# Adaptive-norm layer with sparse attention, spatial gating and a gated residual

A Trainium2 kernel in Tile, and a series of changes to it. Each change is traced through the code, then its result is given.

The projections run as a stream of 624 weight tiles of up to two 128-row slices each: `load_w` fetches three tiles ahead by DMA, `split` makes F32R high and low halves on ScalarE, VectorE and GpSimd, and `multiply` accumulates their products in PSUM. Each visit's result is read two tiles after its last tile, the last visit's after the loop. Side work (modulation, indexer, top-64 mask, attention, spatial mixing, output gates) is written as Python generators in `beside`, which `tick` advances by a credit per tile. Small products go through `misc()` and the two-slot PSUM tag `ms`; their reads wait in `pending` and are issued by `flush()` or by later `misc()` calls. Tracked accesses to tiles and the slot counts of the pools order the engines.

## The inputs

The reference program's inputs, by name, type and shape:

~~~text
x: float32 [1, 256, 4096]
c: float32 [1, 4096]
w_ada: float32 [1, 4096, 12288]
b_ada: float32 [1, 12288]
norm_g: float32 [1, 4096]
w_in: float32 [1, 4096, 15520]
ln_v_g: float32 [1, 2048]
ln_v_b: float32 [1, 2048]
w_s: float32 [1, 16, 128, 128]
b_s: float32 [1, 16, 128]
q_norm_g: float32 [1, 128]
k_norm_g: float32 [1, 128]
rel_bias: float32 [32, 16]
out_norm_a_g: float32 [1, 2048]
out_norm_b_g: float32 [1, 2048]
w_out: float32 [1, 4096, 4096]
~~~

## The kernel

This version passes the check below.

~~~python
import math
from contextlib import ExitStack
import concourse.bass as bass
import concourse.tile as tile
from concourse import mybir
from concourse._compat import with_exitstack
from concourse.masks import make_identity
F32 = mybir.dt.float32
F32R = mybir.dt.float32r
AF = mybir.ActivationFunctionType
OP = mybir.AluOpType
AX = mybir.AxisListType
P = 128
NT = 2
D = 4096
KC = D // P
WA = 2048
WB = 2048
O_UA, O_VA, O_GA = 0, 2048, 4096
O_QB, O_KB, O_VB, O_GB = 6144, 8192, 8704, 9216
O_QI, O_KW = 11264, 15360
HEADS, KV, GROUP = 16, 4, 4
IDX_HEADS = 32
TOPK = 64
BUCKETS = 32
MAX_DIST = 128
NB = 384
EPS = 1e-6
FILL = -(2.0 ** 127)
MARK = -1.5 * (2.0 ** 127)
NEG = -1e30
BLOCKS = [4] * 8
WBUFS = 4
LEAD = 9
AHEAD = 3
POOL_EARLY, POOL_REST = 352, 288
@with_exitstack
def layer(ctx, tc, x, c, w_ada, b_ada, norm_g, w_in, ln_v_g, ln_v_b, w_s, b_s, q_norm_g,
          k_norm_g, rel_bias, out_norm_a_g, out_norm_b_g, w_out, onehot, out):
    nc = tc.nc
    PS = bass.MemoryType.PSUM
    cp = ctx.enter_context(tc.tile_pool(name="consts", bufs=1))
    zp = ctx.enter_context(tc.tile_pool(name="z", bufs=1))
    hp = ctx.enter_context(tc.tile_pool(name="h", bufs=1))
    wp = ctx.enter_context(tc.tile_pool(name="w", bufs=WBUFS))
    sp = ctx.enter_context(tc.tile_pool(name="split", bufs=4))
    t4 = ctx.enter_context(tc.tile_pool(name="t4", bufs=5))
    s2 = ctx.enter_context(tc.tile_pool(name="s2", bufs=3))
    tiny = ctx.enter_context(tc.tile_pool(name="tiny", bufs=1))
    mm = ctx.enter_context(tc.tile_pool(name="mm", bufs=2, space=PS))
    ap = ctx.enter_context(tc.tile_pool(name="acc", bufs=1, space=PS))
    ms = ctx.enter_context(tc.tile_pool(name="ms", bufs=2, space=PS))
    dp = ctx.enter_context(tc.tile_pool(name="scratch", bufs=1, space=bass.MemoryType.DRAM))
    pending = []
    small_ones = [0]
    def after(read):
        pending.append(read)
    def flush():
        while pending:
            pending.pop(0)()
    def misc():
        while len(pending) > 1:
            pending.pop(0)()
        small_ones[0] += 1
        return ms.tile([P, 512], F32, name="ms_ps", tag="ms")
    def small(shape, name):
        return tiny.tile(shape, F32, name=name)
    x_t = x[0].rearrange("(n p) d -> p n d", p=P)
    out_t = out[0].rearrange("(n p) d -> p n d", p=P)
    w_in_t = w_in[0].rearrange("(k p) n -> p k n", p=P)
    w_out_t = w_out[0].rearrange("(k p) n -> p k n", p=P)
    w_ada_t = w_ada[0].rearrange("(k p) (s n) -> p k s n", p=P, s=3)
    ssx = small([P, NT, 4], "ssx")
    xs, xT = [], {}
    starts = [sum(BLOCKS[:b]) for b in range(len(BLOCKS))]
    def load_x(i):
        q, n = divmod(i, NT)
        xt = zp.tile([P, 1024], F32, name="xs", tag=("q0", "q1", "v3", "v2", "q3", "q2", "vb", "k")[i])
        nc.sync.dma_start(xt, x_t[:, n, q * 1024:(q + 1) * 1024])
        xs.append(xt)
        junk = t4.tile([P, 1024], F32, name="xjunk", tag="t4")
        nc.scalar.activation(junk, xt, AF.Square, accum_out=ssx[:, n, q:q + 1])
    v1 = s2.tile([P, 512], F32, name="v1", tag="s2")
    v2 = s2.tile([P, 512], F32, name="v2", tag="s2")
    columns = [(v1[0:32, :P], c[0].rearrange("(r k) -> r k", k=P)),
               (v1[32:96, :P], b_ada[0, 0:2 * D].rearrange("(r k) -> r k", k=P)),
               (v1[96:128, :P], norm_g[0].rearrange("(r k) -> r k", k=P)),
               (v2[0:16, :P], out_norm_a_g[0].rearrange("(r k) -> r k", k=P)),
               (v2[16:32, :P], out_norm_b_g[0].rearrange("(r k) -> r k", k=P)),
               (v2[32:48, :P], b_s[0]), (v2[48:49, :P], q_norm_g), (v2[49:50, :P], k_norm_g)]
    for i, (dst, src) in enumerate(columns):
        load_x(i)
        nc.sync.dma_start(dst, src)
    ident = cp.tile([P, P], F32, name="ident")
    make_identity(nc, ident)
    one = cp.tile([P, 1], F32, name="one")
    nc.vector.memset(one, 1.0)
    keep = cp.tile([P, P], F32, name="keep")
    nc.vector.memset(keep, 1.0)
    ones = cp.tile([P, P], F32R, name="ones")
    nc.scalar.activation(ones, keep, AF.Copy)
    nc.gpsimd.affine_select(keep, keep, pattern=[[1, P]], compare_op=OP.is_ge, fill=0.0,
                            base=0, channel_multiplier=-1)
    flip = cp.tile([P, P], F32, name="flip")
    nc.vector.memset(flip, 0.0)
    nc.gpsimd.affine_select(flip, flip, pattern=[[1, P]], compare_op=OP.not_equal, fill=1.0,
                            base=1 - P, channel_multiplier=1)
    mhalf = cp.tile([P, 1], F32, name="mhalf")
    nc.vector.memset(mhalf, -0.5)
    cols1 = cp.tile([P, P], F32, name="cols1")
    tp = misc()
    nc.tensor.transpose(tp[:, :P], v1[:, :P], ident)
    nc.vector.tensor_copy(cols1, tp[:, :P])
    cols2 = cp.tile([P, 50], F32, name="cols2")
    tp = misc()
    nc.tensor.transpose(tp[:, :50], v2[:50, :P], ident[:50, :50])
    nc.vector.tensor_copy(cols2, tp[:, :50])
    csil = cp.tile([P, KC], F32, name="csil")
    nc.scalar.activation(csil, cols1[:, 0:32], AF.Silu)
    b1 = cp.tile([P, KC], F32, name="b1")
    nc.vector.tensor_scalar(b1, cols1[:, 64:96], 1.0, None, op0=OP.add)
    gqk = cp.tile([P, 1], F32, name="gqk")
    nc.vector.tensor_mul(gqk, cols2[:, 48:49], cols2[:, 49:50])
    def rsqrt_mean(dst, ss, n, width, post=None):
        nc.vector.tensor_scalar(dst, ss, 1.0 / width, EPS, op0=OP.mult, op1=OP.add)
        nc.gpsimd.tensor_tensor(dst, dst, mhalf.to_broadcast([P, n]), op=OP.pow)
        if post is not None:
            nc.vector.tensor_scalar(dst, dst, post, None, op0=OP.mult)
    ada_loads = []
    for b_, nk_ in enumerate(BLOCKS):
        if b_:
            per = 4 // nk_
            ada_loads += [(k0, per, 0, 2, starts[b_] * P, nk_ * P) for k0 in range(0, KC, per)]
    ada_loads += [("norm", 1, 0, 1, 512 * g_, 1024) for g_ in range(4)]
    for i_ in range(4):
        ada_loads += [(k0, 1, 2, 1, 1024 * i_, 1024) for k0 in list(range(KC)) + [None]]
    ada_tiles = []
    def load_ada(room=None):
        if ada_loads:
            k0, per, s0, ns, d0, width = ada_loads.pop(0)
            if room:
                wt = zp.tile([P, per, ns, width], F32, name="wa", tag=room)
            else:
                wt = wp.tile([P, per, ns, width], F32, name="wa", tag="wa", bufs=2)
            if k0 == "norm":
                for a, src in enumerate((ln_v_g, ln_v_b)):
                    r = src[0:1, d0:d0 + 512]
                    nc.sync.dma_start(wt[:, 0, 0, a * 512:(a + 1) * 512],
                                      bass.AP(tensor=r.tensor, offset=r.offset, ap=[[0, P], [1, 512]]))
            elif k0 is None:
                nc.sync.dma_start(wt[0:1, 0, 0], b_ada[0:1, 2 * D + d0:2 * D + d0 + width])
            else:
                for kk in range(per):
                    nc.sync.dma_start(wt[:, kk], w_ada_t[:, k0 + kk, s0:s0 + ns, d0:d0 + width])
            ada_tiles.append((wt, room))
    def ada_gemv(ns, width):
        acc = ap.tile([P, 2, 512], F32, name="acc")
        flat = acc.rearrange("p a b -> p (a b)")
        per = 1024 // (ns * width)
        two = per == 2
        for k0 in range(0, KC, per):
            wt, room = ada_tiles.pop(0)
            for kk in range(per):
                k = k0 + kk
                src = wt[:, kk].rearrange("p s w -> p (s w)")
                dst = acc[:, k % 2] if two else flat
                if k < per:
                    nc.vector.tensor_scalar(dst, src, csil[:, k:k + 1], None, op0=OP.mult)
                else:
                    nc.vector.scalar_tensor_tensor(dst, src, csil[:, k:k + 1], dst,
                                                   op0=OP.mult, op1=OP.add)
            if not room:
                load_ada()
            yield
        return acc
    def first_ada():
        w = BLOCKS[0] * P
        acc = ap.tile([P, 2, 512], F32, name="acc")
        nc.vector.memset(acc, 0.0)
        accs = t4.tile([P, 2, 512], F32, name="accs", tag="t4")
        for k in range(KC):
            spare = k % 6 > 1
            wt = wp.tile([P, 2, w], F32, name="wa", tag="raw" if spare else "wa", bufs=WBUFS if spare else 2)
            nc.sync.dma_start(wt, w_ada_t[:, k, 0:2, 0:w])
            i = k // 2
            if k + 1 == KC:
                return accs, acc, wt
            if k % 2 == 0:
                g = 32 * (i % 4)
                for s in range(2):
                    nc.tensor.matmul(acc[g:g + 1, s, :w], csil[:, k:k + 1], wt[:, s], start=i < 4,
                                     stop=i >= KC // 2 - 4)
            elif i == 0:
                nc.vector.tensor_scalar(accs, wt, csil[:, k:k + 1], None, op0=OP.mult)
            else:
                nc.vector.scalar_tensor_tensor(accs, wt, csil[:, k:k + 1], accs, op0=OP.mult, op1=OP.add)
    def end_first_ada(accs, acc, wt):
        half = BLOCKS[0] * P // 2
        for a in (0, half):
            z = accs[:, :, a:a + half]
            nc.vector.scalar_tensor_tensor(z, wt[:, :, a:a + half], csil[:, KC - 1:KC], z, op0=OP.mult, op1=OP.add)
            nc.vector.tensor_add(z, z, acc[:, :, a:a + half])
    def turn_x(b):
        nk = BLOCKS[b]
        if b:
            xT[b] = hp.tile([P, nk, 256], F32, name=f"xT{starts[b]}", tag=f"hl{starts[b]}")
        else:
            xT[b] = zp.tile([P, nk, 256], F32, name="xT0", tag="qi5")
        tp = mm.tile([P, 2, 512], F32, name="x_ps", tag="mm").rearrange("p a b -> p (a b)")
        for j in range(nk):
            q, k = divmod(starts[b] + j, 8)
            for n in range(NT):
                nc.tensor.transpose(tp[:, j * 256 + n * P:j * 256 + (n + 1) * P],
                                    xs[2 * q + n][:, k * P:(k + 1) * P], ident)
        dst = xT[b].rearrange("p a b -> p (a b)")
        if b % 2:
            nc.vector.tensor_copy(dst, tp[:, :nk * 256])
        else:
            nc.scalar.activation(dst, tp[:, :nk * 256], AF.Copy)
    def finish_x():
        rx = small([P, NT], "rx")
        nc.vector.tensor_reduce(rx, ssx, AX.X, OP.add)
        rsqrt_mean(rx, rx, NT, float(D))
        for i in range(8):
            r = rx[:, i % NT:i % NT + 1]
            if i % 2 == 0:
                nc.vector.tensor_scalar(xs[i], xs[i], r, None, op0=OP.mult)
            else:
                nc.scalar.mul(xs[i], xs[i], r)
        turn_x(0)
    h_hi, h_lo, h_both = {}, {}, {}
    def sum_mods(b, accs):
        nk = BLOCKS[b]
        mp = misc()
        for s in range(2):
            for j in range(nk):
                nc.tensor.matmul(mp[:, s * nk + j:s * nk + j + 1], accs[:, s, j * P:(j + 1) * P],
                                 one, start=True, stop=True)
        return mp
    def mods(b, mp):
        k0, nk = starts[b], BLOCKS[b]
        md = tiny.tile([P, 2, 4], F32, name="md", tag="md", bufs=2)
        nc.vector.tensor_add(md[:, 0, :nk], mp[:, 0:nk], cols1[:, 32 + k0:32 + k0 + nk])
        nc.vector.tensor_add(md[:, 1, :nk], mp[:, nk:2 * nk], b1[:, k0:k0 + nk])
        nc.vector.tensor_mul(md[:, 1, :nk], md[:, 1, :nk], cols1[:, 96 + k0:96 + k0 + nk])
        return md
    def modulate(b, md, j, dst):
        for i in (j, j + 1):
            nc.scalar.activation(dst[:, i - j], xT[b][:, i], AF.Identity, scale=md[:, 1, i:i + 1],
                                 bias=md[:, 0, i:i + 1])
    def side_by_side(b, hts):
        both = s2.tile([P, BLOCKS[b], 2, 64], F32R, name="both", tag="s2")
        for i, ht in enumerate(hts):
            j = slice(2 * i, 2 * i + 2)
            nc.scalar.activation(both[:, j, 0], ht[:, :, 64:P], AF.Copy)
            nc.vector.tensor_sub(both[:, j, 1], ht[:, :, 64:P], both[:, j, 0].bitcast(F32))
        for j in range(BLOCKS[b]):
            h_both[starts[b] + j] = both[:, j].rearrange("p a b -> p (a b)")
    def keep_h(b, hh, hl):
        for j in range(BLOCKS[b]):
            h_hi[starts[b] + j] = hh[:, j]
            h_lo[starts[b] + j] = hl[:, j]
    def first_h(sums):
        end_first_ada(*sums)
        accs, nk = sums[0], BLOCKS[0]
        mps = []
        for j in range(0, nk, 2):
            mp = misc()
            for s in range(2):
                for i in range(2):
                    nc.tensor.matmul(mp[:, 2 * s + i:2 * s + i + 1], accs[:, s, (j + i) * P:(j + i + 1) * P],
                                     one, start=True, stop=True)
            mps.append(mp)
        pool_cols[0] = 512
        split(0)
        split(1)
        pool_cols[0] = POOL_EARLY
        hh = hp.tile([P, nk, 256], F32R, name="hh0")
        hts = []
        md = tiny.tile([P, 2, 4], F32, name="md", tag="md", bufs=2)
        hl = hp.tile([P, nk, 256], F32R, name="hl0", tag="hl0")
        for j, mp in zip(range(0, nk, 2), mps):
            c = slice(j, j + 2)
            nc.vector.tensor_add(md[:, 1, c], mp[:, 2:4], b1[:, c])
            nc.vector.tensor_mul(md[:, 1, c], md[:, 1, c], cols1[:, 96 + j:98 + j])
            nc.vector.tensor_add(md[:, 0, c], mp[:, 0:2], cols1[:, 32 + j:34 + j])
            modulate(0, md, j, hh[:, c])
            hts.append(s2.tile([P, 2, 256], F32, name="ht", tag="s2"))
            for i in (j, j + 1):
                nc.vector.tensor_scalar(hts[-1][:, i - j], xT[0][:, i], md[:, 1, i:i + 1], md[:, 0, i:i + 1],
                                        op0=OP.mult, op1=OP.add)
            nc.vector.tensor_sub(hl[:, c], hts[-1], hh[:, c].bitcast(F32))
        keep_h(0, hh, hl)
        return hts
    def all_h():
        for b in range(1, len(BLOCKS)):
            acc = yield from ada_gemv(2, BLOCKS[b] * P)
            accs = t4.tile([P, 2, 512], F32, name="accs", tag="t4")
            nc.scalar.activation(accs, acc, AF.Copy)
            later(7, make_h(b, accs), 7)
            yield
    def make_h(b, accs):
        k0, nk = starts[b], BLOCKS[b]
        mp = sum_mods(b, accs)
        box = []
        after(lambda: box.append(mods(b, mp)))
        yield
        if not box:
            flush()
        md = box[0]
        hh = hp.tile([P, nk, 256], F32R, name=f"hh{k0}")
        hts, hl = [], None
        for j in range(0, nk, 2):
            modulate(b, md, j, hh[:, j:j + 2])
            yield
            hts.append(s2.tile([P, 2, 256], F32, name="ht", tag="s2"))
            modulate(b, md, j, hts[-1])
            yield
        hl = hp.tile([P, nk, 256], F32R, name=f"hl{k0}", tag=f"hl{k0}")
        for j in range(0, nk, 2):
            nc.gpsimd.tensor_sub(hl[:, j], hts[j // 2][:, 0], hh[:, j].bitcast(F32))
            nc.vector.tensor_sub(hl[:, j + 1], hts[j // 2][:, 1], hh[:, j + 1].bitcast(F32))
            if j + 2 == nk:
                h_both.clear()
                side_by_side(b, hts)
                keep_h(b, hh, hl)
            yield
    beside = []
    pool_cols = [POOL_EARLY]
    def later(steps, gen, tiles, after=0, first=False):
        b = [gen, steps / tiles, -after * steps / tiles]
        beside.insert(0, b) if first else beside.append(b)
        return b
    def tick():
        small_ones[0] = 0
        for b in list(beside):
            b[2] += b[1]
        for b in list(beside):
            if small_ones[0] > 1:
                break
            again = False
            while b[2] >= 1.0:
                b[2] -= 1.0
                if again:
                    flush()
                again = True
                if next(b[0], "end") == "end":
                    beside.remove(b)
                    break
    def finish(*which):
        for b in which or list(beside):
            flush()
            for _ in b[0]:
                flush()
            if b in beside:
                beside.remove(b)
    visits = []
    stream = []
    def visit(src, parts, ks, c0, w, read, packed=False, before=None):
        v = dict(src=src, parts=parts, ks=ks, c0=c0, w=w, read=read, packed=packed, before=before)
        visits.append(v)
        for i in range(0, len(ks), 2):
            stream.append((v, i))
    raws = {}
    def load_w(t):
        if t >= len(stream) or t in raws:
            return
        v, i = stream[t]
        nk, w, c0 = min(2, len(v["ks"]) - i), v["w"], v["c0"]
        raw = wp.tile([P, 2, 512], F32, name="raw")
        raw = raw[:, :nk]
        nc.sync.dma_start(raw[:, :, :w], v["src"][:, v["ks"][i]:v["ks"][i] + nk, c0:c0 + w])
        raws[t] = raw
    halves = {}
    def split(t):
        raw, w = raws.pop(t), stream[t][0]["w"]
        nk = raw.shape[1]
        hi = [sp.tile([P, 512], F32R, name="whi") for _ in range(nk)]
        lo = [sp.tile([P, 512], F32R, name="wlo") for _ in range(nk)]
        for kk in range(nk):
            nc.scalar.activation(hi[kk][:, :w], raw[:, kk, :w], AF.Copy)
        left = nk * pool_cols[0] * w // 1024 * 2
        for kk in range(nk):
            cut = w - min(left, w)
            left -= w - cut
            if cut:
                nc.vector.tensor_sub(lo[kk][:, :cut], raw[:, kk, :cut], hi[kk][:, :cut].bitcast(F32))
            if cut < w:
                nc.gpsimd.tensor_sub(lo[kk][:, cut:w], raw[:, kk, cut:w], hi[kk][:, cut:w].bitcast(F32))
        halves[t] = hi, lo
    def multiply(t):
        v, i = stream[t]
        hi, lo = halves.pop(t)
        if i == 0:
            if v is visits[-1]:
                v["ps"] = [misc() for _ in range(NT)]
            else:
                both = mm.tile([P, NT, 512], F32, name="mm_ps", tag="mm")
                v["all"], v["ps"] = both, [both[:, n] for n in range(NT)]
        (ah, al), w, ks = v["parts"], v["w"], v["ks"][i:i + len(hi)]
        def half(a, k, n):
            return a[k][:, n * P:(n + 1) * P]
        todo = []
        for k, b in zip(ks, hi):
            if v["packed"]:
                todo += [(0, h_both[k], b), (1, half(ah, k, 1), b), (1, half(al, k, 1), b)]
            else:
                todo += [(n, half(a, k, n), b) for a in (ah, al) for n in range(NT)]
        for k, b in zip(ks, lo):
            todo += [(n, h_both[k] if v["packed"] and n == 0 else half(ah, k, n), b) for n in range(NT)]
        if t + 1 == len(stream):
            todo.sort(key=lambda x: x[0])
        ends = {n: max(j for j, x in enumerate(todo) if x[0] == n) for n in range(NT)}
        begun = set() if i == 0 else {0, 1}
        for j, (n, a, b) in enumerate(todo):
            nc.tensor.matmul(v["ps"][n][:, :w], a, b[:, :w], start=n not in begun,
                             stop=i + len(hi) == len(v["ks"]) and j == ends[n])
            begun.add(n)
    reads = []
    def step(t, ada=None):
        due = [v for u, v in reads if u <= t]
        del reads[:len(due)]
        if t not in halves:
            split(t)
        if ada:
            ada(t)
        flush()
        for v in due:
            v["read"](v)
        v, i = stream[t]
        if i == 0 and v["before"]:
            v["before"]()
        tick()
        multiply(t)
        if i + 2 >= len(v["ks"]):
            reads.append((t + 2, v))
    groups = {}
    early = []
    def add_group(name, c0, w):
        early.append((c0, w, [(name, 0, w)]))
    add_group("kw", O_KW, 160)
    for g in range(8):
        add_group(f"qi{g}", O_QI + 512 * g, 512)
    for g in range(4):
        add_group(f"v{g}", O_VA + 512 * g, 512)
    for g in range(4):
        groups[f"u{g}"] = t4.tile([P, NT, 512], F32, name=f"u{g}", tag="t4")
        early.append((O_UA + 512 * g, 512, [(f"u{g}", 0, 512)]))
    for g in range(4):
        add_group(f"q{g}", O_QB + 512 * g, 512)
    add_group("k", O_KB, 512)
    add_group("vb", O_VB, 512)
    rb_d = dp.tile([HEADS, NB], F32, name="rb_d")
    yb = {}
    ix = {}
    norms = {}
    def indexer():
        t = t4.tile([P, 1024], F32, name="ix", tag="t4")
        kiT, mask = t[:, :256], t[:, 640:]
        score = [t[:, 256:384], t[:, 384:640]]
        ix.update(mask=mask, score=score)
        rbt = cp.tile([BUCKETS, HEADS], F32, name="rbt")
        nc.sync.dma_start(rbt, rel_bias)
        oh = s2.tile([BUCKETS, 512], F32, name="oh", tag="s2")
        nc.sync.dma_start(oh[:, :NB], onehot)
        yield
        yield
        tb = misc()
        nc.tensor.matmul(tb[:HEADS, :NB], rbt, oh[:, :NB], start=True, stop=True)
        def read():
            rbs = s2.tile([HEADS, 512], F32, name="rbs", tag="s2")
            nc.vector.tensor_copy(rbs[:, :NB], tb[:HEADS, :NB])
            nc.sync.dma_start(rb_d, rbs[:, :NB])
        after(read)
        yield
        kw = groups["kw"]
        wi = small([P, NT, IDX_HEADS], "wi")
        fold = cp.tile([P, 64], F32, name="fold")
        nc.vector.tensor_add(fold, flip[:, :64], flip[:, 64:])
        tp = misc()
        for n in range(NT):
            nc.tensor.transpose(tp[:, n * P:(n + 1) * P], kw[:, n, :P], ident)
        after(lambda: nc.vector.tensor_copy(kiT, tp[:, :256]))
        tw = misc()
        for n in range(NT):
            nc.tensor.matmul(tw[:, n * IDX_HEADS:(n + 1) * IDX_HEADS], flip, kw[:, n, P:160],
                             start=True, stop=True)
        after(lambda: nc.vector.tensor_scalar(wi.rearrange("p a b -> p (a b)"), tw[:, :NT * IDX_HEADS],
                                              IDX_HEADS ** -0.5 * P ** -0.5, None, op0=OP.mult))
        yield
        def turn(g, n):
            tp = misc()
            q = 64 * (n + 1)
            for hh in range(4):
                z = groups[f"qi{g}"][:, n, hh * P:(hh + 1) * P]
                if n:
                    nc.tensor.transpose(tp[:, hh * P:(hh + 1) * P], z, flip)
                else:
                    nc.tensor.matmul(tp[:, hh * q:(hh + 1) * q], z, fold, start=True, stop=True)
            box = []
            def read():
                box.append(s2.tile([P, 512], F32, name="qit", tag="s2"))
                nc.scalar.activation(box[0][:, :4 * q], tp[:, :4 * q], AF.Copy)
            after(read)
            return box
        def weigh(g, n, qt):
            S = P * (n + 1)
            q = 64 * (n + 1)
            per = 512 // S
            sc = score[n][:q]
            for h0 in range(0, 4, per):
                dots = misc()
                for a in range(per):
                    nc.tensor.matmul(dots[:q, a * S:(a + 1) * S], qt[:, (h0 + a) * q:(h0 + a + 1) * q],
                                     kiT[:, :S], start=True, stop=True)
                def read(dots=dots, h0=h0):
                    r = s2.tile([P, 512], F32, name="rel", tag="s2")
                    nc.scalar.activation(r[:q], dots[:q], AF.Relu)
                    for a in range(per):
                        hd = g * 4 + h0 + a
                        ws = wi[:q, n, hd:hd + 1]
                        if hd == 0:
                            nc.vector.tensor_scalar(sc, r[:q, :S], ws, None, op0=OP.mult)
                        else:
                            nc.vector.scalar_tensor_tensor(sc, r[:q, a * S:(a + 1) * S], ws, sc,
                                                           op0=OP.mult, op1=OP.add)
                after(read)
        for g in range(8):
            for n in range(NT):
                qt = turn(g, n)
                yield
                if not qt:
                    flush()
                weigh(g, n, qt[0])
                yield
    ssa = small([P, NT, 4], "ssa")
    ssb = small([P, NT, 4], "ssb")
    def sum_squares(dst, z, g):
        for n in range(NT):
            j = s2.tile([P, 512], F32, name="junk", tag="s2")
            nc.scalar.activation(j, z[:, n], AF.Square, accum_out=dst[:, n, g:g + 1])
    def rms(ss, name):
        r = small([P, NT], name)
        nc.vector.tensor_reduce(r, ss, AX.X, OP.add)
        rsqrt_mean(r, r, NT, float(WA))
        return r
    def attend():
        mask, score = ix["mask"], ix["score"]
        def choose():
            for n in range(NT):
                S = P * (n + 1)
                q = 64 * (n + 1)
                whole = mask[:, :P] if n == 0 else mask[:, P:]
                sc, m = score[n][:q], whole[:q]
                nc.gpsimd.affine_select(sc, sc, pattern=[[-1, S]], compare_op=OP.is_ge, fill=FILL,
                                        base=n * P + P - 1, channel_multiplier=-1)
                if n == 0:
                    nc.gpsimd.memset(whole[q:], 0.0)
                yield
                mx = small([P, 8], f"mx{n}")[:q]
                for i in range(TOPK // 8):
                    nc.vector.max(mx, sc)
                    nc.vector.match_replace(out=sc, in_to_replace=mx, in_values=sc, imm_value=MARK)
                    if i % 2:
                        yield
                nc.vector.tensor_scalar(m, sc, MARK, None, op0=OP.is_equal)
                nc.vector.tensor_scalar(m, m, 1.0, -NEG, op0=OP.subtract, op1=OP.mult)
                yield
                nc.gpsimd.affine_select(whole, whole, pattern=[[-1, S]], compare_op=OP.is_ge, fill=NEG,
                                        base=n * P + P - 1, channel_multiplier=-1)
        ssq = small([P, NT, HEADS], "ssq")
        ssk = small([P, NT, KV], "ssk")
        def squares():
            for n in range(NT):
                for g in range(-1, 4):
                    z = groups["k" if g < 0 else f"q{g}"][:, n]
                    for h in range(4):
                        j = s2.tile([P, P], F32, name="junk", tag="s2")
                        nc.scalar.activation(j, z[:, h * P:(h + 1) * P], AF.Square, accum_out=(
                            ssk[:, n, h:h + 1] if g < 0 else ssq[:, n, 4 * g + h:4 * g + h + 1]))
                    yield
        both = squares()
        for _ in choose():
            next(both, None)
            yield
        for _ in both:
            yield
        rk = small([P, NT * KV], "rk")
        rsqrt_mean(rk, ssk.rearrange("p a b -> p (a b)"), NT * KV, float(P))
        yield
        rq = small([P, NT * HEADS], "rq")
        for j in range(0, NT * HEADS, 8):
            rsqrt_mean(rq[:, j:j + 8], ssq.rearrange("p a b -> p (a b)")[:, j:j + 8], 8, float(P))
            yield
        kT = zp.tile([P, KV, 256], F32, name="kT", tag="qi0")
        for n in range(NT):
            for h in range(KV):
                kk = groups["k"][:, n, h * P:(h + 1) * P]
                nc.vector.tensor_scalar(kk, kk, rk[:, n * KV + h:n * KV + h + 1], None, op0=OP.mult)
            yield
        tq = misc()
        nc.tensor.matmul(tq[:, :NT * HEADS], flip, rq, start=True, stop=True)
        after(lambda: nc.vector.tensor_scalar(rq, tq[:, :NT * HEADS], P ** -0.5, None, op0=OP.mult))
        yield
        for h in range(0, KV, 2):
            tp = misc()
            for a in range(2):
                for n in range(NT):
                    nc.tensor.transpose(tp[:, a * 256 + n * P:a * 256 + (n + 1) * P],
                                        groups["k"][:, n, (h + a) * P:(h + a + 1) * P], ident)
            after(lambda h=h, tp=tp: nc.vector.tensor_scalar(
                kT[:, h:h + 2].rearrange("p a b -> p (a b)"), tp, gqk[:, 0:1], None, op0=OP.mult))
            yield
        room, bias = {}, {}
        room[-1] = zp.tile([P, 1024], F32, name="wk", tag="qi3")
        spans = [slice(n * P, n * P + P * (n + 1)) for n in range(NT)]
        def turn_q(g, n):
            tp = misc()
            for hh in range(4):
                nc.tensor.transpose(tp[:, hh * P:(hh + 1) * P], groups[f"q{g}"][:, n, hh * P:(hh + 1) * P],
                                    flip)
            after(lambda: nc.scalar.activation(groups[f"q{g}"][:, n], tp, AF.Copy))
        def load_bias(h):
            row = rb_d[h:h + 1, :]
            bias[h] = room[h - 1][:, 0:256]
            nc.sync.dma_start(bias[h], bass.AP(tensor=row.tensor, offset=row.offset, ap=[[1, P], [1, 256]]))
        def logits(h):
            g, hh = divmod(h, 4)
            room[h] = zp.tile([P, 1024], F32, name="wk", tag=f"qi{1 + h % 3}")
            T, TM, L = bias.pop(h), room[h][:, 256:640], room[h][:, 640:1024]
            nc.gpsimd.tensor_add(TM[:, :P], T[:, P:], mask[:, :P])
            nc.gpsimd.tensor_add(TM[:, P:], T, mask[:, P:])
            lg = misc()
            for n, a in enumerate(spans):
                nc.tensor.matmul(lg[:, a], groups[f"q{g}"][:, n, hh * P:(hh + 1) * P], kT[:, g, :P * (n + 1)],
                                 start=True, stop=True)
            def read():
                st = tiny.tile([P, 3 * NT], F32, name="st", tag="st", bufs=3)
                for n, a in enumerate(spans):
                    nc.vector.scalar_tensor_tensor(L[:, a], lg[:, a], rq[:, n * HEADS + h:n * HEADS + h + 1],
                                                   TM[:, a], op0=OP.mult, op1=OP.add)
                for n, a in enumerate(spans):
                    nc.vector.tensor_reduce(st[:, n:n + 1], L[:, a], AX.X, OP.max, negate=True)
                room[h, "st"] = st
            after(read)
        def exponentials(h):
            st, L = room[h, "st"], room[h][:, 640:1024]
            for n, a in enumerate(spans):
                nc.scalar.activation(L[:, a], L[:, a], AF.Exp, bias=st[:, n:n + 1], accum_out=st[:, 2 + n:3 + n])
        def normalise(h):
            st, L = room.pop((h, "st")), room[h][:, 640:1024]
            nc.vector.reciprocal(st[:, 4:6], st[:, 2:4])
            for n, a in enumerate(spans):
                nc.vector.tensor_scalar(L[:, a], L[:, a], st[:, 4 + n:5 + n], None, op0=OP.mult)
        def turn_p(h):
            tp = misc()
            for i in range(3):
                nc.tensor.transpose(tp[:, i * P:(i + 1) * P], room[h][:, 640 + i * P:640 + (i + 1) * P], flip)
            after(lambda: nc.scalar.activation(room[h][:, 256:640], tp[:, :NB], AF.Copy))
        def apply(h):
            g, hh = divmod(h, 4)
            pT = room.pop(h)[:, 256:640]
            vv = [groups["vb"][:, n, g * P:(g + 1) * P] for n in range(NT)]
            o = misc()
            nc.tensor.matmul(o[:, :P], pT[:, :P], vv[0], start=True, stop=True)
            nc.tensor.matmul(o[:, P:2 * P], pT[:, P:2 * P], vv[0], start=True, stop=False)
            nc.tensor.matmul(o[:, P:2 * P], pT[:, 2 * P:3 * P], vv[1], start=False, stop=True)
            def read():
                nc.scalar.activation(groups[f"q{g}"][:, :, hh * P:(hh + 1) * P],
                                     o[:, :NT * P].rearrange("p (n d) -> p n d", n=NT), AF.Copy)
                if hh == 3:
                    yb[g] = groups[f"q{g}"]
                    sum_squares(ssb, yb[g], g)
            after(read)
        for n in range(NT):
            turn_q(0, n)
        load_bias(0)
        yield
        for h in range(HEADS + 2):
            if h < HEADS:
                logits(h)
            if h + 1 < HEADS:
                load_bias(h + 1)
            if 1 <= h <= HEADS:
                normalise(h - 1)
            yield
            if h >= 2:
                apply(h - 2)
            if h % 4 == 3 and h + 1 < HEADS:
                turn_q(h // 4 + 1, 0)
            yield
            if h < HEADS:
                exponentials(h)
            if 1 <= h <= HEADS:
                turn_p(h - 1)
            if h % 4 == 3 and h + 1 < HEADS:
                turn_q(h // 4 + 1, 1)
            yield
        flush()
        norms["b"] = rms(ssb, "rb")
    def norm_v():
        stats = small([P, NT, 4, 6], "stats")
        for g in range(4):
            z = groups[f"v{g}"]
            nc.scalar.activation(z, z, AF.Gelu_apprx_tanh)
            for n in range(NT):
                nc.vector.bn_stats(stats[:, n, g], z[:, n])
            yield
        mv = small([P, NT, 2], "mv")
        for n in range(NT):
            nc.vector.bn_aggr(mv[:, n], stats[:, n].rearrange("p a b -> p (a b)"))
        rv = small([P, NT], "rv")
        nc.vector.tensor_scalar(rv, mv[:, :, 1], EPS, None, op0=OP.add)
        nc.gpsimd.tensor_tensor(rv, rv, mhalf.to_broadcast([P, NT]), op=OP.pow)
        for g in range(4):
            z = groups[f"v{g}"]
            rows = ada_tiles.pop(0)[0][:, 0, 0]
            lg, lb = rows[:, :512], rows[:, 512:]
            for n in range(NT):
                nc.vector.scalar_tensor_tensor(z[:, n], z[:, n], mv[:, n, 0:1], lg,
                                               op0=OP.subtract, op1=OP.mult)
            yield
            for n in range(NT):
                nc.vector.scalar_tensor_tensor(z[:, n], z[:, n], rv[:, n:n + 1], lb,
                                               op0=OP.mult, op1=OP.add)
            load_ada()
            yield
        begin_gates()
    every = list(range(KC))
    def add_to(parts, first):
        def read(v):
            (name, _, w), = parts
            if name not in groups:
                groups[name] = zp.tile([P, NT, w], F32, name=name, tag=name)
            z, p = groups[name], v["all"][:, :, :w]
            if first:
                nc.scalar.activation(z, p, AF.Copy)
            else:
                nc.vector.tensor_add(z, z, p)
        return read
    mixed_order, others = early[:1], early[9:]
    for i in range(8):
        n_others = round((i + 0.5) * 11 / 8)
        mixed_order += others[len(mixed_order) - 1 - i:n_others] + [early[1 + i]]
    mixed_order += others[n_others:]
    for b, nk in enumerate(BLOCKS):
        for c0, w, parts in (early if b + 1 == len(BLOCKS) else mixed_order):
            visit(w_in_t, (h_hi, h_lo), list(range(starts[b], starts[b] + nk)), c0, w, add_to(parts, b == 0),
                  packed=parts[0][0].startswith("qi"))
    n_early = len(stream)
    def mix(g):
        z = groups[f"v{g}"]
        wr = s2.tile([P, 4, P], F32, name="wsr", tag="s2")
        nc.sync.dma_start(wr, w_s[0, 4 * g:4 * g + 4].rearrange("h t s -> t h s"))
        u = groups[f"u{g}"]
        nc.scalar.activation(u, u, AF.Gelu_apprx_tanh)
        yield
        yield
        tp = misc()
        for hh in range(4):
            nc.tensor.transpose(tp[:, hh * P:(hh + 1) * P], wr[:, hh], ident)
        wT = s2.tile([P, 4, P], F32, name="wsT", tag="s2")
        after(lambda: nc.vector.tensor_mul(wT, tp.rearrange("p (h t) -> p h t", h=4),
                                           keep[:, None, :].to_broadcast([P, 4, P])))
        yield
        yield
        for h0 in range(0, 4, 2):
            m = misc()
            for a in range(2):
                hc = slice((h0 + a) * P, (h0 + a + 1) * P)
                mv_ = m[:, a * 256:(a + 1) * 256].rearrange("p (n c) -> p n c", n=NT)
                nc.tensor.matmul(mv_, wT[:, h0 + a], z[:, :, hc], start=True, stop=True)
            def read(m=m, h0=h0):
                for a in range(2):
                    hc = slice((h0 + a) * P, (h0 + a + 1) * P)
                    mv_ = m[:, a * 256:(a + 1) * 256].rearrange("p (n c) -> p n c", n=NT)
                    h = 4 * g + h0 + a
                    nc.vector.scalar_tensor_tensor(z[:, :, hc], mv_, cols2[:, 32 + h:33 + h], u[:, :, hc],
                                                   op0=OP.add, op1=OP.mult)
            after(read)
        yield
    def mixes():
        for g in range(4):
            yield from mix(g)
            if g:
                sum_squares(ssa, groups[f"v{g - 1}"], g - 1)
        yield
        sum_squares(ssa, groups["v3"], 3)
        yield
        norms["a"] = rms(ssa, "ra")
    y_hi, y_lo = {}, {}
    def gate_visits(c0, ztag, ltag, before, gcol, kbase):
        def reader(g):
            def read(v):
                r = before()
                z = groups[f"{ztag}{g}"]
                sg = t4.tile([P, NT, 512], F32, name="sg", tag="t4")
                nc.scalar.activation(sg, v["all"], AF.Silu)
                later(4, turn_y(z, sg, r, g, ztag, ltag, gcol, kbase), 4, 1, first=True)
            return read
        for g in range(4):
            visit(w_in_t, (h_hi, h_lo), every, c0 + 512 * g, 512, reader(g))
    def turn_y(z, sg, r, g, ztag, ltag, gcol, kbase):
        for n in range(NT):
            nc.vector.scalar_tensor_tensor(z[:, n], z[:, n], r[:, n:n + 1], sg[:, n], op0=OP.mult, op1=OP.mult)
        yield
        yield
        tps = []
        for j0 in range(0, 4, 2):
            tp = misc()
            for a in range(2):
                for n in range(NT):
                    nc.tensor.transpose(tp[:, a * 256 + n * P:a * 256 + (n + 1) * P],
                                        z[:, n, (j0 + a) * P:(j0 + a + 1) * P], ident)
            tps.append(tp)
            if len(tps) == 1:
                after(lambda: None)
        def halve():
            yh = zp.tile([P, 4, 256], F32R, name=f"yh{kbase}_{g}", tag=f"{ztag}{g}")
            yl = zp.tile([P, 4, 256], F32R, name=f"yl{kbase}_{g}", tag=ltag(g))
            src = [tps[j // 2][:, (j % 2) * 256:(j % 2 + 1) * 256] for j in range(4)]
            gc = [cols2[:, gcol + 4 * g + j:gcol + 4 * g + j + 1] for j in range(4)]
            for j in range(4):
                nc.scalar.mul(yh[:, j], src[j], gc[j])
            for j in range(4):
                nc.vector.scalar_tensor_tensor(yl[:, j], src[j], gc[j], yh[:, j].bitcast(F32),
                                               op0=OP.mult, op1=OP.subtract)
                y_hi[kbase + 4 * g + j] = yh[:, j]
                y_lo[kbase + 4 * g + j] = yl[:, j]
        after(halve)
        yield
    gates = {}
    def make_gate(i):
        acc = yield from ada_gemv(1, 1024)
        tag = ("t4", "k", "vb", "t4")[i]
        accs = (t4 if tag == "t4" else zp).tile([P, 2, 512], F32, name="accs", tag=tag)
        nc.scalar.activation(accs, acc, AF.Copy)
        yield
        fl = accs.rearrange("p a b -> p (a b)")
        nc.vector.tensor_add(fl[0:1], fl[0:1], ada_tiles.pop(0)[0][0:1, 0, 0])
        load_ada()
        yield
        for a in range(2):
            hi = s2.tile([P, 512], F32R, name="ghi", tag="s2")
            lo = s2.tile([P, 512], F32R, name="glo", tag="s2")
            nc.scalar.activation(hi, accs[:, a], AF.Copy)
            nc.gpsimd.tensor_sub(lo, accs[:, a], hi.bitcast(F32))
            yield
            m = misc()
            nc.tensor.matmul(m, ones, hi, start=True, stop=False)
            nc.tensor.matmul(m, ones, lo, start=False, stop=True)
            def read(m=m, a=a):
                nc.scalar.activation(accs[:, a], m, AF.Copy)
                gates[2 * i + a] = accs[:, a]
            after(read)
        yield
    GATE_STEPS = 4 * 37
    def all_gates():
        for i in range(4):
            yield from make_gate(i)
    def branch_a():
        finish(mixed)
        return norms["a"]
    def branch_b():
        finish(att)
        return norms["b"]
    gate_visits(O_GA, "v", lambda g: f"qi{4 + g}", branch_a, 0, 0)
    gate_visits(O_GB, "q", lambda g: f"qi{g}", branch_b, 16, 16)
    def out_visits():
        def visit_of(g):
            box = []
            def before():
                box.append(t4.tile([P, NT, 512], F32, name="xres", tag="t4"))
                nc.sync.dma_start(box[0], x_t[:, :, 512 * g:512 * (g + 1)])
            def read(v):
                while g not in gates:
                    next(gat[0])
                    flush()
                for n in range(NT):
                    t = s2.tile([P, 512], F32, name="yt", tag="s2")
                    nc.vector.tensor_mul(t, v["ps"][n], gates[g])
                    (nc.vector if g == 7 and n else nc.gpsimd).tensor_add(t, t, box[0][:, n])
                    nc.sync.dma_start(out_t[:, n, 512 * g:512 * (g + 1)], t)
            visit(w_out_t, (y_hi, y_lo), every, 512 * g, 512, read, before=before)
        for g in range(8):
            visit_of(g)
    out_visits()
    per_chunk = [len(early) * -(-nk // 2) for nk in BLOCKS]
    at = [sum(per_chunk[:b]) for b in range(len(BLOCKS))]
    hs = all_h()
    steps, owed = 0, 0.0
    until = [0]
    for v, _ in stream[:n_early]:
        until.append(until[-1] + (10 if v["packed"] else 12) * (v["w"] + 32))
    def pace(t):
        nonlocal steps, owed
        cols = until[t + 1] - until[t]
        owed += max([((KC + 1) * b - steps) * cols / max(until[max(at[b] - LEAD, 0)] - until[t], cols)
                     for b in range(1, len(BLOCKS)) if (KC + 1) * b > steps] + [0.0])
        while owed >= 1.0:
            owed -= 1.0
            steps += 1
            next(hs, None)
    last = at[-1]
    per = per_chunk[-1] // len(early)
    start = {}
    def at_tile(t, begin):
        start.setdefault(t, []).append(begin)
    att = mixed = gat = None
    def begin_attend():
        nonlocal att
        att = later(77, attend(), 79)
    def begin_mixes():
        nonlocal mixed
        mixed = later(28, mixes(), 21)
    def begin_gates():
        nonlocal gat
        gat = later(GATE_STEPS, all_gates(), 184, 50)
    at_tile(last + 7, lambda: later(36, indexer(), n_early - last - 8))
    at_tile(last + 13 * per + 2, lambda: later(13, norm_v(), 12))
    at_tile(last + 20 * per + 1, begin_mixes)
    at_tile(n_early, begin_attend)
    finish_x()
    for b in range(1, len(BLOCKS)):
        turn_x(b)
    sums = first_ada()
    for t in range(AHEAD):
        load_w(t)
    load_ada()
    load_ada()
    with tc.manual_schedule():
        hts = first_h(sums)
        for t in range(len(stream)):
            for begin in start.get(t, ()):
                begin()
            load_w(t + AHEAD)
            if t == last:
                pool_cols[0] = POOL_REST
            step(t, pace if t < last else None)
            if t == 1:
                side_by_side(0, hts)
            elif t == 2:
                for room in ("q2", "q3", "k", "vb"):
                    load_ada(room)
        for _, v in reads:
            v["read"](v)
_INS = ['x', 'c', 'w_ada', 'b_ada', 'norm_g', 'w_in', 'ln_v_g', 'ln_v_b', 'w_s', 'b_s', 'q_norm_g',
        'k_norm_g', 'rel_bias', 'out_norm_a_g', 'out_norm_b_g', 'w_out']
_OUTS = [((1, 256, 4096), 'float32')]
def _bucket_onehot():
    import numpy as np
    n = np.maximum(255 - np.arange(NB), 0)
    half = BUCKETS // 2
    nf = np.maximum(n, 1).astype(np.float32)
    big = half + (np.log(nf / np.float32(half)) / np.float32(math.log(MAX_DIST / half))
                  * np.float32(BUCKETS - half)).astype(np.int32)
    bucket = np.where(n < half, n, np.minimum(big, BUCKETS - 1))
    return (np.arange(BUCKETS)[:, None] == bucket[None, :]).astype(np.float32)
def kernel(**inputs):
    import numpy as _np
    import concourse.bacc as _bacc
    import concourse.tile as _tile
    from concourse import mybir as _mybir
    from concourse.bass_utils import run_bass_kernel_spmd as _run
    nc = _bacc.Bacc("TRN2", target_bir_lowering=False, num_devices=1)
    arrays, args = {}, []
    for name in _INS + ['onehot']:
        a = _bucket_onehot() if name == 'onehot' else _np.ascontiguousarray(inputs[name])
        arrays[f"in_{name}_dram"] = a
        args.append(nc.dram_tensor(f"in_{name}_dram", a.shape, _mybir.dt.from_np(a.dtype),
                                   kind="ExternalInput").ap())
    for i, (shape, dtype) in enumerate(_OUTS):
        dt = _mybir.dt.from_np(_np.dtype(dtype))
        args.append(nc.dram_tensor(f"out_{i}_dram", shape, dt, kind="ExternalOutput").ap())
    with _tile.TileContext(nc) as tc:
        layer(tc, *args)
    r = _run(nc, [arrays], core_ids=[0])
    got = tuple(r.results[0][f"out_{i}_dram"] for i in range(len(_OUTS)))
    return got[0]
~~~

## The check

Each version is built for the chip and then run in the instruction-level simulator with its race detector on. The run must end, and the outputs must be finite and agree with the reference within bounds. A version can fail by a data race (a PSUM bank conflict among them), a semaphore race, a deadlock, NaN or inf, wrong values, a read of memory that it has not written, or a refusal by the build. The simulator fills memory that was never written with NaN and refuses most reads of bytes that still belong to an earlier tile. Tile gives a tile its slot at its first write; tiles of one tag take their slots in the order in which the code first writes them, while other ready work may be reordered; a deadlock over slots is found when the kernel is built.

## Change 1, to the kernel above

~~~diff
--- before.py
+++ after.py
@@ -417,13 +417,11 @@
                              stop=i + len(hi) == len(v["ks"]) and j == ends[n])
             begun.add(n)
     reads = []
-    def step(t, ada=None):
+    def step(t):
         due = [v for u, v in reads if u <= t]
         del reads[:len(due)]
         if t not in halves:
             split(t)
-        if ada:
-            ada(t)
         flush()
         for v in due:
             v["read"](v)
@@ -592,15 +590,15 @@
         for j in range(0, NT * HEADS, 8):
             rsqrt_mean(rq[:, j:j + 8], ssq.rearrange("p a b -> p (a b)")[:, j:j + 8], 8, float(P))
             yield
+        tq = misc()
+        nc.tensor.matmul(tq[:, :NT * HEADS], flip, rq, start=True, stop=True)
+        after(lambda: nc.vector.tensor_scalar(rq, tq[:, :NT * HEADS], P ** -0.5, None, op0=OP.mult))
         kT = zp.tile([P, KV, 256], F32, name="kT", tag="qi0")
         for n in range(NT):
             for h in range(KV):
                 kk = groups["k"][:, n, h * P:(h + 1) * P]
                 nc.vector.tensor_scalar(kk, kk, rk[:, n * KV + h:n * KV + h + 1], None, op0=OP.mult)
             yield
-        tq = misc()
-        nc.tensor.matmul(tq[:, :NT * HEADS], flip, rq, start=True, stop=True)
-        after(lambda: nc.vector.tensor_scalar(rq, tq[:, :NT * HEADS], P ** -0.5, None, op0=OP.mult))
         yield
         for h in range(0, KV, 2):
             tp = misc()
@@ -915,7 +913,7 @@
         mixed = later(28, mixes(), 21)
     def begin_gates():
         nonlocal gat
-        gat = later(GATE_STEPS, all_gates(), 184, 50)
+        gat = later(GATE_STEPS, all_gates(), 234)
     at_tile(last + 7, lambda: later(36, indexer(), n_early - last - 8))
     at_tile(last + 13 * per + 2, lambda: later(13, norm_v(), 12))
     at_tile(last + 20 * per + 1, begin_mixes)
@@ -934,9 +932,11 @@
             for begin in start.get(t, ()):
                 begin()
             load_w(t + AHEAD)
-            if t == last:
+            if t < last:
+                pace(t)
+            elif t == last:
                 pool_cols[0] = POOL_REST
-            step(t, pace if t < last else None)
+            step(t)
             if t == 1:
                 side_by_side(0, hts)
             elif t == 2:
~~~

The change calls `pace(t)` before `step`, moves the `tq` block ahead of the `kT` scaling, and spreads `all_gates` over 234 tiles without a delay. Two things are to be checked: whether each `accs` of `make_gate` takes its `t4`, `k` or `vb` slot without waiting on a later instruction, and whether `h_hi`, `h_lo` and `h_both` hold the right block at every `multiply`.

`begin_gates` runs on the 13th step of `norm_v`, not before tile 361. At 148/234 steps a tile, the four `accs` are first written on steps 33, 70, 107 and 144, not before tiles 414, 472, 531 and 589. `finish(mixed)` at tile 385 has emitted the last reads of the `u` tiles, so of five `t4` slots the first meets only `ix` and `sg`. `finish(att)` at tile 449 has emitted the last reads of `groups["k"]` and `groups["vb"]`. The fourth meets `xres` tiles. Every wait is on earlier instructions. The last step is due 234 tiles after `begin_gates`, as with 50 + 184.

`pace` owes all missing steps at tile `at[b] - 10` and runs less than one step (8316 columns) ahead, so step 33b falls at `at[b] - 11` or `at[b] - 10`. `make_h` takes seven ticks from there: `h_both.clear()` and `keep_h` run at `at[b] - 5` or `at[b] - 4`. A block's last packed `multiply` is at `at[b] - 9`; the next block's first is at `at[b] + 4`, or `at[b] + 2` in the last. `h_hi` and `h_lo` only gain keys, so each `multiply` finds its block.

Verdict: it passes the check.

Result: the version passed the check.

## Change 2, on top of change 1

~~~diff
--- before.py
+++ after.py
@@ -590,15 +590,15 @@
         for j in range(0, NT * HEADS, 8):
             rsqrt_mean(rq[:, j:j + 8], ssq.rearrange("p a b -> p (a b)")[:, j:j + 8], 8, float(P))
             yield
-        tq = misc()
-        nc.tensor.matmul(tq[:, :NT * HEADS], flip, rq, start=True, stop=True)
-        after(lambda: nc.vector.tensor_scalar(rq, tq[:, :NT * HEADS], P ** -0.5, None, op0=OP.mult))
         kT = zp.tile([P, KV, 256], F32, name="kT", tag="qi0")
         for n in range(NT):
             for h in range(KV):
                 kk = groups["k"][:, n, h * P:(h + 1) * P]
                 nc.vector.tensor_scalar(kk, kk, rk[:, n * KV + h:n * KV + h + 1], None, op0=OP.mult)
             yield
+        tq = misc()
+        nc.tensor.matmul(tq[:, :NT * HEADS], flip, rq, start=True, stop=True)
+        after(lambda: nc.vector.tensor_scalar(rq, tq[:, :NT * HEADS], P ** -0.5, None, op0=OP.mult))
         yield
         for h in range(0, KV, 2):
             tp = misc()
@@ -913,7 +913,7 @@
         mixed = later(28, mixes(), 21)
     def begin_gates():
         nonlocal gat
-        gat = later(GATE_STEPS, all_gates(), 234)
+        gat = later(GATE_STEPS, all_gates(), 222, 50)
     at_tile(last + 7, lambda: later(36, indexer(), n_early - last - 8))
     at_tile(last + 13 * per + 2, lambda: later(13, norm_v(), 12))
     at_tile(last + 20 * per + 1, begin_mixes)
~~~

The change puts the `tq` block back after the `kk` scaling and paces `all_gates` over 222 tiles after a delay of 50. Two things are to be checked: whether every `misc()` tile of `make_gate` gets an `ms` slot without waiting on the last visit's `v["ps"]`, and whether `rq` is flipped and scaled once before `logits` reads it.

The early part has 8 x 46 = 368 tiles and each of the 16 later visits has 16, so the last visit starts at tile 608. `norm_v` starts at tile 350 with 13/12 steps a tile; its 13th step, which calls `begin_gates`, is not before tile 361. The credit starts at -33.3 and gains 2/3 a tile: it allows at most 131 steps by tile 608, and the read of g = 4 can force one or two more. The `m` of `gates[6]` and of `gates[7]` belong to steps 147 and 148.

`multiply` at tile 608 gives both `ms` slots to `v["ps"]`. At tile 609 the read of g = 6 drives `next(gat[0])` to the first `m`, which finds no slot. The slots are released by the last read, which multiplies by `gates[7]`; that needs the second `m`, behind the first. Its `lo` waits too: the three `s2` slots hold the first `hi` and `lo`, kept for the blocked matmuls, and the second `hi`.

`rq` passes `flip` and `P ** -0.5` once, ahead of `logits`, which is right. The circle over `ms` remains, and the build deadlocks.

Verdict: it deadlocks.

Result: the version deadlocked.

~~~text
DeadlockException: Deadlock detected!
Tile ms_ps_17396 (needed by I-17397, InstMatmult from kernel.py::848) is waiting for a slot of tag 'ms' of pool 'ms' (bufs=2); all of that tag's slots are held by ms_ps_17333, ms_ps_17334.
Tile glo_17400 (needed by I-17402, InstTensorTensor from kernel.py::845) is waiting for a slot of tag 's2' of pool 's2' (bufs=3); all of that tag's slots are held by ghi_17392, ghi_17399, glo_17393.
If the tiles on a line above must be live at the same time, raise bufs= for their tag or give some of them another tag.
  line 975, in kernel: with _tile.TileContext(nc) as tc:
~~~

## Change 3, to the kernel above

~~~diff
--- before.py
+++ after.py
@@ -915,7 +915,7 @@
         mixed = later(28, mixes(), 21)
     def begin_gates():
         nonlocal gat
-        gat = later(GATE_STEPS, all_gates(), 184, 50)
+        gat = later(GATE_STEPS, all_gates(), 222, 50)
     at_tile(last + 7, lambda: later(36, indexer(), n_early - last - 8))
     at_tile(last + 13 * per + 2, lambda: later(13, norm_v(), 12))
     at_tile(last + 20 * per + 1, begin_mixes)
~~~

The change raises the number of tiles over which `begin_gates` spreads `all_gates` from 184 to 222, keeping the delay of 50. Two things are to be checked: whether `gates[g]` is filled before each output `read` multiplies by it, and whether the `misc()` calls of `make_gate` can get `ms` slots given when the last visit takes its `v["ps"]`.

Each output `read` runs `while g not in gates:` with `next(gat[0])` and `flush()` ahead of its `tensor_mul`. In code order the activation that writes `accs[:, a]` therefore stands before the multiply by `gates[g]`, however far the pacing has come.

The `m` tiles of `gates[6]` and `gates[7]` are taken on steps 147 and 148 of 4 x 37. `begin_gates` is called by the 13th step of `norm_v`, begun at tile 350 at 13/12 a tile, so not before tile 361. By tile 608 there are at most 247 ticks, and (247 - 50) x 148/222 is 131 steps; the read of g = 4 can force one or two more. Tile 608, 368 + 15 x 16, opens the last visit, and its `v["ps"]` takes both `ms` slots.

At tile 609 the read of g = 6 drives the generator to step 147, whose `m` needs an `ms` slot. Both stay held until the last read multiplies `v["ps"]` by `gates[7]`. That comes from the second `m`, queued behind the first; its `lo` finds three `s2` slots held by `hi`, `lo` and the second `hi`. Nothing in this circle can start.

Verdict: it deadlocks.

Result: the version deadlocked.

~~~text
DeadlockException: Deadlock detected!
Tile ms_ps_17396 (needed by I-17397, InstMatmult from kernel.py::850) is waiting for a slot of tag 'ms' of pool 'ms' (bufs=2); all of that tag's slots are held by ms_ps_17333, ms_ps_17334.
Tile glo_17400 (needed by I-17402, InstTensorTensor from kernel.py::847) is waiting for a slot of tag 's2' of pool 's2' (bufs=3); all of that tag's slots are held by ghi_17392, ghi_17399, glo_17393.
If the tiles on a line above must be live at the same time, raise bufs= for their tag or give some of them another tag.
  line 975, in kernel: with _tile.TileContext(nc) as tc:
~~~
